# A change to a kernel

A Trainium2 kernel in Tile. Each change is traced through the code before it is run; then its result is given, and at the end why.

## The inputs

From the reference program:

~~~python
D_MODEL = 2048
BATCH = 1
SEQ = 512
DEPTH = 1
D_MIX = D_MODEL
D_RNN = D_MIX // 2
RNN_BLOCKS = 16
RNN_BLOCK = D_RNN // RNN_BLOCKS
CONV_WIDTH = 4
LRU_C = 8.0
MLA_HEADS = 8
QK_NOPE = 128
QK_ROPE = 64
V_HEAD = 128
D_ATT = MLA_HEADS * V_HEAD
Q_LORA = 512
KV_LORA = 512
ROPE_THETA = 10000.0
Q_BLOCK = 128
EPS = 1e-6
IN_SPLITS = (D_RNN, D_RNN, Q_LORA, KV_LORA, QK_ROPE, D_ATT)
D_IN = D_RNN + D_RNN + Q_LORA + KV_LORA + QK_ROPE + D_ATT
ADA_SCALE = 0.5
kernel_name = "hymba_rglru_mla_adaln_layer"
_drawn_inputs = setup_inputs
def setup_inputs(seed: int = 0) -> dict:
    key = jax.random.key(seed)
    ks = jax.random.split(key, 24)
    f32 = jnp.float32
    nrm = lambda k, shape, s: jax.random.normal(k, shape, f32) * s
    gain = lambda k, n: 1.0 + 0.02 * jax.random.normal(k, (DEPTH, n), f32)
    x = jax.random.normal(ks[0], (BATCH, SEQ, D_MODEL), f32)
    c = jax.random.normal(ks[1], (BATCH, D_MODEL), f32)
    offsets = jax.random.randint(ks[2], (BATCH, 1), 0, 1024, dtype=jnp.int32)
    positions = offsets + jnp.arange(SEQ, dtype=jnp.int32)[None, :]
    u = jax.random.uniform(ks[3], (DEPTH, D_RNN), f32, 0.9, 0.999)
    sl = u ** (1.0 / LRU_C)
    lru_lambda = jnp.log(sl) - jnp.log1p(-sl)
    return {
        "x": x,
        "c": c,
        "positions": positions,
        "w_ada": nrm(ks[4], (DEPTH, D_MODEL, 3 * D_MODEL), ADA_SCALE * D_MODEL ** -0.5),
        "b_ada": nrm(ks[5], (DEPTH, 3 * D_MODEL), 0.01),
        "w_in": nrm(ks[6], (DEPTH, D_MODEL, D_IN), D_MODEL ** -0.5),
        "conv_w": nrm(ks[7], (DEPTH, CONV_WIDTH, D_RNN), CONV_WIDTH ** -0.5),
        "conv_b": nrm(ks[8], (DEPTH, D_RNN), 0.01),
        "w_rg_a": nrm(ks[9], (DEPTH, RNN_BLOCKS, RNN_BLOCK, RNN_BLOCK), RNN_BLOCK ** -0.5),
        "b_rg_a": nrm(ks[10], (DEPTH, D_RNN), 0.01),
        "w_rg_x": nrm(ks[11], (DEPTH, RNN_BLOCKS, RNN_BLOCK, RNN_BLOCK), RNN_BLOCK ** -0.5),
        "b_rg_x": nrm(ks[12], (DEPTH, D_RNN), 0.01),
        "lru_lambda": lru_lambda,
        "q_a_norm": gain(ks[13], Q_LORA),
        "w_uq": nrm(ks[14], (DEPTH, Q_LORA, MLA_HEADS * (QK_NOPE + QK_ROPE)), Q_LORA ** -0.5),
        "kv_a_norm": gain(ks[15], KV_LORA),
        "w_ukv": nrm(ks[16], (DEPTH, KV_LORA, MLA_HEADS * (QK_NOPE + V_HEAD)), KV_LORA ** -0.5),
        "q_norm_nope": gain(ks[17], QK_NOPE),
        "q_norm_rope": gain(ks[18], QK_ROPE),
        "k_norm_nope": gain(ks[19], QK_NOPE),
        "k_norm_rope": gain(ks[20], QK_ROPE),
        "w_out": nrm(ks[21], (DEPTH, D_MIX, D_MODEL), D_MIX ** -0.5),
    }
def setup_inputs(seed=0):
    import zlib
    import numpy as np
    out = dict(_drawn_inputs(seed))
    spreads = {}
    factors = {'b_ada': 5.21,
     'conv_b': 8.0,
     'b_rg_a': 200.0,
     'b_rg_x': 64.0,
     'q_a_norm': 8.0,
     'w_uq': 3.6,
     'kv_a_norm': 8.0,
     'q_norm_nope': 8.0,
     'q_norm_rope': 8.0,
     'k_norm_nope': 8.0,
     'k_norm_rope': 8.0}
    for name, (base, spread) in spreads.items():
        noise = np.random.default_rng([zlib.crc32(name.encode()), seed]).standard_normal(out[name].shape)
        drawn = base * np.exp(spread * noise) if base else spread * noise
        out[name] = __import__('jax').numpy.asarray(drawn.astype(out[name].dtype))
    for name, factor in factors.items():
        out[name] = (out[name] * factor).astype(out[name].dtype)
    return out
~~~

## The kernel

This version passes the check below. Parts that the changes do not touch are left out, as marked.

~~~python
import itertools
import math
from contextlib import ExitStack, nullcontext
import numpy as np
import concourse.bass as bass
import concourse.bacc as bacc
import concourse.tile as tile
from concourse import mybir
from concourse.bass_utils import run_bass_kernel_spmd
F32 = mybir.dt.float32
F32R = mybir.dt.float32r
BF16 = mybir.dt.bfloat16
I32 = mybir.dt.int32
AF = mybir.ActivationFunctionType
ALU = mybir.AluOpType
AX = mybir.AxisListType
P = 128
S = 512
D = 2048
NK = D // P
NT = S // P
CHUNKS = ((0, 2), (2, 3), (5, 4), (9, 7))
EPS = 1e-6
MLA_H = 8
WIDE = (3, 2, 2)
NARROW = (3, 3, 3)
NPRE = 1
NPOST = 2
NF = 8
GROUP = (4, 2, 2, 1)
MORDER = tuple(range(8)) + tuple(range(20, 24)) + tuple(range(16, 20)) + tuple(range(8, 16)) + tuple(range(24, 32))
TK = (7, 10, 10, 10, 10)
GSTART = 22
NB0 = 0
NB1 = 1
P0 = 8
XA = 4
SETUP = (1, 2)
NACC = 6
GAHEAD = 5
GRATE = 1.7
BANKS = dict(u=(0, 1), f=(2,), sc=(4, 5), tp=(6,), op=(6,), tq=(7,), oa=(2, 3, 0, 1, 7, 4, 5, 6))
QUOTA = (13, 6, 5, 6, 10)
MAGIC = 12582912.0
C_BADA, C_CW, C_CB, C_BA, C_BX, C_LAM, C_QA, C_KVA, NVEC = 0, 48, 80, 88, 96, 104, 112, 116, 120
R_QN, R_KN, R_QR, R_KR, R_IF, R_ID, R_MK, NROW = 0, 128, 256, 320, 384, 416, 544, 672
TWO_PI = 2.0 * math.pi
def _cut(v, q):
    return round(v / q) * q
P1C = _cut(TWO_PI, 2.0 ** -9)
P2C = _cut(TWO_PI - P1C, 2.0 ** -21)
P3C = TWO_PI - P1C - P2C
def _mod2pi(v):
    return v - round(v / TWO_PI) * TWO_PI
C20, C8 = _mod2pi(2.0 ** 20), _mod2pi(256.0)
C20H, C8H = _cut(C20, 2.0 ** -9), _cut(C8, 2.0 ** -9)
INV_FREQ = np.array([
# ... lines 58 to 66 left out
def body(ctx, nc, tc, a):
    V, G, A, PE, DMA = nc.vector, nc.gpsimd, nc.scalar, nc.tensor, nc.sync
    last_tab = [None]
    def act(out, in_, func, **kw):
        return A.activation(out=out, in_=in_, func=func, **kw)
    def tab(out, in_, func, **kw):
        if last_tab[0] is None:
            i = act(out, in_, func, **kw)
        else:
            with tc.issue_after(last_tab[0]):
                i = act(out, in_, func, **kw)
        last_tab[0] = i.ins if hasattr(i, "ins") else i
        return i
    def stt(out, in0, scalar, in1, op0, op1, **kw):
        return V.scalar_tensor_tensor(out=out, in0=in0, scalar=scalar, in1=in1, op0=op0, op1=op1, **kw)
    mark = [None]
    def behind():
        return tc.issue_after(mark[0]) if mark[0] is not None else nullcontext()
    def ins_of(i):
        return i.ins if hasattr(i, "ins") else i
    def ts(o, i, s1, s2, o0, o1=None):
        if s2 is None:
            return V.tensor_scalar(out=o, in0=i, scalar1=s1, scalar2=None, op0=o0)
        return V.tensor_scalar(out=o, in0=i, scalar1=s1, scalar2=s2, op0=o0, op1=o1)
    def tt(o, x, y, op):
        return V.tensor_tensor(out=o, in0=x, in1=y, op=op)
    def split(hi, lo, src):
        act(hi, src, AF.Copy)
        tt(lo, src, hi.bitcast(F32), ALU.subtract)
    def mm(out, lhsT, rhs, start, stop, **kw):
        PE.matmul(out=out, lhsT=lhsT, rhs=rhs, start=start, stop=stop, **kw)
    def mm3(out, wh, wl, xh, xl, start, stop, **kw):
        mm(out, wh, xh, start, False, **kw)
        mm(out, wh, xl, False, False, **kw)
        mm(out, wl, xh, False, stop, **kw)
    def cols(i):
        return slice(i * P, (i + 1) * P)
    def mm_hi(out, wh, c0, xs, start):
        for i, (xh, xl) in enumerate(xs):
            mm(out, wh[:, cols(c0 + i)], xh, start and i == 0, False)
            mm(out, wh[:, cols(c0 + i)], xl, False, False)
    def mm_lo(out, wl, c0, xs, stop):
        for i, (xh, _) in enumerate(xs):
            mm(out, wl[:, cols(c0 + i)], xh, False, stop and i == len(xs) - 1)
    def mm3s(out, wh, wl, xs, start, stop):
        mm_hi(out, wh, 0, xs, start)
        mm_lo(out, wl, 0, xs, stop)
    def run(gen):
        for _ in gen:
            pass
    ctx.enter_context(tc.manual_schedule(engines={mybir.EngineType.SP}))
    cst = ctx.enter_context(tc.tile_pool(name="cst", bufs=1))
    pj = ctx.enter_context(tc.tile_pool(name="pj", bufs=1))
    big = ctx.enter_context(tc.tile_pool(name="big", bufs=1))
    psp = ctx.enter_context(tc.tile_pool(name="psp", bufs=1, space=bass.MemoryType.PSUM))
    wctx = ExitStack()
    WT = ("wraw", "whi", "wlo")
    wpool = [[wctx.enter_context(tc.tile_pool(name=t, bufs=1)) for t in WT], 2 * S, WIDE]
    p1ctx = ExitStack()
    p1 = p1ctx.enter_context(tc.tile_pool(name="p1", bufs=1))
    cyc = {}
    def banks(**kinds):
        for kind, lst in kinds.items():
            cyc[kind] = itertools.cycle(lst)
    def bank(kind, name):
        return psp.tile([P, S], F32, tag=f"b{next(cyc[kind])}", name=name)
    banks(mm=(0, 1, 2, 3, 4, 5), aux=(6, 7))
    def pjt(n, dt=F32, name=None):
        return pj.tile([P, S], dt, tag=f"pj{n}", name=name or f"pj{n}")
    def bigt(n, name, dt=F32):
        return big.tile([P, 2, S], dt, tag=f"B{n}", name=name)
    raws = itertools.cycle((None, None, None, 16, 17))
    def wtile(tag, name, dt=F32R):
        pools, n, bufs = wpool
        i = WT.index(tag)
        return pools[i].tile([P, n], dt, tag=tag, name=name, bufs=bufs[i])
    def wraw():
        n = next(raws) if wpool[1] > S and extra_raw[0] else None
        return wtile("wraw", "wraw", F32) if n is None else bigt(n, "wraw").rearrange("p k s -> p (k s)")
    extra_raw = [True]
    def wload(src, n):
        raw = wraw()
        DMA.dma_start(out=raw[:, :n], in_=src)
        hi, lo = wtile("whi", "whi"), wtile("wlo", "wlo")
        split(hi[:, :n], lo[:, :n], raw[:, :n])
        return hi, lo
    NB = 18
    vec = cst.tile([P, NVEC], F32, name="vec")
    row = cst.tile([P, NROW], F32, name="row")
    pos_i = p1.tile([P, NT], I32, name="pos_i")
    ident = row[:, R_ID:R_ID + P]
    ident_b = cst.tile([P, P], BF16, name="ident_b")
    mask_b = cst.tile([P, P], BF16, name="mask_b")
    ones = cst.tile([P, P], F32, name="ones")
    mhalf = cst.tile([P, 8], F32, name="mhalf")
    mod = cst.tile([P, 48], F32, name="mod")
    modh = cst.tile([P, 48], F32, name="modh")
    rl = cst.tile([P, 2, 2, NT], F32, name="rl")
    qtab = cst.tile([P, 2, NT, 64], F32, name="qtab")
    ktab = pjt(33, F32, "ktab").rearrange("p (f i c) -> p f i c", f=2, i=NT)
    sp8 = cst.tile([P, 8], F32, name="sp8")
    nsp8 = cst.tile([P, 8], F32, name="nsp8")
    kst_h = cst.tile([P, S], F32R, name="kst_h")
    kst_l = cst.tile([P, S], F32R, name="kst_l")
    crow = bigt(15, "crow")
    crow2 = bigt(14, "crow2")
    for i, t in enumerate((crow, crow2)):
        DMA.dma_start(out=t[0:1], in_=a["c"][:, i * 1024:(i + 1) * 1024])
    V.memset(ones, 1.0)
    G.memset(mhalf, -0.5)
    def rsq(out, ss, scale, n):
        G.tensor_scalar(out=out, in0=ss, scalar1=scale, scalar2=EPS, op0=ALU.mult, op1=ALU.add)
        G.tensor_tensor(out=out, in0=out, in1=mhalf[:, :n], op=ALU.pow)
    cb = p1.tile([P, 4, S], F32, name="cb")
    for q in range(4):
        cb_ps = bank("mm", "cb_ps")
        mm(cb_ps, ones[0:1, :], (crow, crow2)[q // 2][0:1, q % 2], True, True)
        tab(cb[:, q], cb_ps, AF.Silu)
    xt = {}
    xn = [0]
    def xslot(name):
        n = xn[0]
        xn[0] += 1
        return pjt((36, 37, 34, 35)[n % 4], F32, name)
    def xload(k, keep=False):
        xt[k] = pjt(34 + k, F32, f"x{k}") if keep else xslot(f"x{k}")
        DMA.dma_start(out=xt[k], in_=a["x"][k])
    an = [0]
    ttr_last = [None]
    def ttr(t, cv, j, first, last):
        with behind():
            ttr_last[0] = V.tensor_tensor_reduce(
                out=t, in0=t, in1=cv, op0=ALU.mult, op1=ALU.add, scale=1.0,
                scalar=vec[:, C_BADA + j:C_BADA + j + 1] if first else modh[:, j:j + 1],
                accum_out=(mod if last else modh)[:, j:j + 1])
    def ada(j, parts=1):
        t = p1.tile([P, 4, S], F32, tag="ada", name="ada", bufs=3)
        w = 4 // parts
        for n in range(parts):
            c = slice(n * w, (n + 1) * w)
            DMA.dma_start(out=t[:, c], in_=a["ada"][j][:, n * w * S:(n + 1) * w * S].rearrange("p (k s) -> p k s", k=w))
            ttr(t[:, c], cb[:, c], j, n == 0, n == parts - 1)
            yield
    def ada_late(j, cbt, ring):
        for hf in range(2):
            t = bigt(ring[an[0] % len(ring)], "ada")
            an[0] += 1
            DMA.dma_start(out=t, in_=a["ada"][j][:, hf * 1024:(hf + 1) * 1024].rearrange("p (k s) -> p k s", k=2))
            ttr(t, cbt[hf], j, hf == 0, hf == 1)
            yield
    def setup_rope():
        rt = bigt(12, "rt").rearrange("p k s -> p (k s)")
        tmp = lambda nm: rt[:, "abcde".index(nm) * P:("abcde".index(nm) + 1) * P]
        posf = p1.tile([P, NT], F32, tag="posf", name="posf")
        V.tensor_copy(out=posf, in_=pos_i)
        ang, nn, n2, xx, kk = tmp("a"), tmp("b"), tmp("c"), tmp("d"), tmp("e")
        for i in range(NT):
            ts(ang[:, i * 32:(i + 1) * 32], row[:, R_IF:R_IF + 32], posf[:, i:i + 1], None, ALU.mult)
        def rnd(o, i, s):
            ts(o, i, s, MAGIC, ALU.mult, ALU.add)
            ts(o, o, -MAGIC, None, ALU.add)
        def fma(o, i, s, o2):
            stt(o, i, s, o2, ALU.mult, ALU.add)
        rnd(nn, ang, 1.0 / 256.0)
        fma(ang, nn, -256.0, ang)
        rnd(n2, nn, 1.0 / 4096.0)
        fma(nn, n2, -4096.0, nn)
        ts(xx, n2, C20H, None, ALU.mult)
        fma(xx, nn, C8H, xx)
        rnd(kk, xx, 1.0 / TWO_PI)
        for c in (P1C, P2C, P3C):
            fma(xx, kk, -c, xx)
        fma(xx, n2, C20 - C20H, xx)
        fma(xx, nn, C8 - C8H, xx)
        rnd(kk, ang, 1.0 / TWO_PI)
        for c in (P1C, P2C, P3C):
            fma(ang, kk, -c, ang)
        tt(xx, xx, ang, ALU.add)
        rnd(kk, xx, 1.0 / TWO_PI)
        for c in (P1C, P2C, P3C):
            fma(xx, kk, -c, xx)
        ts(xx, xx, 3.1415925, -3.1415925, ALU.min, ALU.max)
        sn, cs = nn, n2
        tab(sn, xx, AF.Sin)
        tab(cs, xx, AF.Sin, scale=0.5)
        tt(cs, cs, cs, ALU.mult)
        ts(cs, cs, -2.0, 1.0, ALU.mult, ALU.add)
        sm = (128 + 64) ** -0.5
        ts(row[:, R_QN:R_QN + P], row[:, R_QN:R_QN + P], sm, None, ALU.mult)
        ts(row[:, R_QR:R_QR + 64], row[:, R_QR:R_QR + 64], sm, None, ALU.mult)
        for t, g0 in ((qtab, R_QR), (ktab, R_KR)):
            for f, sc in enumerate((cs, sn)):
                for hf in range(2):
                    gv = row[:, g0 + 32 * hf:g0 + 32 * hf + 32].rearrange("p (o c) -> p o c", o=1)
                    tt(t[:, f, :, 32 * hf:32 * hf + 32], sc.rearrange("p (i c) -> p i c", i=NT),
                       gv.broadcast_to([P, NT, 32]), ALU.mult)
        V.tensor_copy(out=ident_b, in_=ident)
        V.tensor_copy(out=mask_b, in_=row[:, R_MK:R_MK + P])
    def setup_sp():
        lam = vec[:, C_LAM:C_LAM + 8]
        tmp = lambda nm: p1.tile([P, 8], F32, tag="sp" + nm, name="sp" + nm)
        ab, s, y, y2, acc, rc = (tmp(x) for x in "abcdef")
        act(ab, lam, AF.Abs)
        tab(s, ab, AF.Sigmoid, scale=-1.0)
        ts(rc, s, -1.0, 2.0, ALU.mult, ALU.add)
        V.reciprocal(out=rc, in_=rc)
        tt(y, s, rc, ALU.mult)
        tt(y2, y, y, ALU.mult)
        V.memset(acc, 1.0 / 17.0)
        for kx in range(7, -1, -1):
            tt(acc, acc, y2, ALU.mult)
            ts(acc, acc, 1.0 / (2 * kx + 1), None, ALU.add)
        tt(acc, acc, y, ALU.mult)
        ts(rc, lam, -1.0, 0.0, ALU.mult, ALU.max)
        ts(rc, rc, 8.0, None, ALU.mult)
        stt(sp8, acc, 16.0, rc, ALU.mult, ALU.add)
        ts(nsp8, sp8, -1.0, None, ALU.mult)
    ss8 = p1.tile([P, 8], F32, name="ss8")
    sqj = bigt(13, "sqj").rearrange("p k s -> p (k s)")
    def xsq(i):
        for j in range(2):
            t = bigt(2 + 2 * i + j, "xtok").rearrange("p k s -> p (k s)")
            DMA.dma_start(out=t, in_=a["xtok"][i][:, j * 1024:(j + 1) * 1024])
            act(sqj, t, AF.Square, accum_out=ss8[:, j * 4 + i:j * 4 + i + 1])
            if j == 0:
                for k in range(KT0):
                    PE.transpose(xps[k][:, i * P:(i + 1) * P], t[:, k * P:(k + 1) * P], ident)
    hh, hl = {}, {}
    ada0 = [ada(16, 2), ada(0, 2)]
    KT0 = CHUNKS[0][1]
    DMA.dma_start(out=ident, in_=a["row"][:, R_ID:R_ID + P])
    xps = [bank("aux", "xps") for k in range(KT0)]
    for i in range(NT + 1):
        if i == XA:
            DMA.dma_start(out=vec, in_=a["vec"])
            ts(vec[:, 16:32], vec[:, 16:32], 1.0, None, ALU.add)
            run(ada0[0])
        if i < NT:
            xsq(i)
    for k in range(KT0):
        xt[k] = pjt(34 + k, F32, f"x{k}")
        V.tensor_copy(out=xt[k], in_=xps[k])
    rx = p1.tile([P, NT], F32, name="rx")
    G.tensor_tensor(out=rx, in0=ss8[:, 0:4], in1=ss8[:, 4:8], op=ALU.add)
    rsq(rx, rx, 1.0 / D, NT)
    rb_ps = bank("aux", "rb_ps")
    for i in range(NT):
        mm(rb_ps[:, i * P:(i + 1) * P], rx[:, i:i + 1].broadcast_to([P, P]), ident, True, True)
    rb = p1.tile([P, S], F32, tag="rb", name="rb")
    act(rb, rb_ps, AF.Copy)
    def make_h(k):
        if k >= CHUNKS[0][1]:
            xload(k)
            G.tensor_tensor(out=xt[k], in0=xt[k], in1=rb, op=ALU.mult)
        parts = 2 if k < KT0 else 1
        if k:
            yield from ada(16 + k, parts)
        yield from ada0[1] if k == 0 else ada(k, parts)
        x = xt[k]
        t = bigt(k, f"h{k}", F32R)
        hh[k], hl[k] = t[:, 0], t[:, 1]
        if k < CHUNKS[0][1]:
            stt(x, x, mod[:, 16 + k:17 + k], rb, ALU.mult, ALU.mult)
            ts(hh[k], x, mod[:, k:k + 1], None, ALU.add)
            i = stt(hl[k], x, mod[:, k:k + 1], hh[k].bitcast(F32), ALU.add, ALU.subtract)
            mark[0] = ins_of(i)
        else:
            act(hh[k], x, AF.Identity, scale=mod[:, 16 + k:17 + k], bias=mod[:, k:k + 1])
            act(x, x, AF.Identity, scale=mod[:, 16 + k:17 + k], bias=mod[:, k:k + 1])
            tt(hl[k], x, hh[k].bitcast(F32), ALU.subtract)
    run(make_h(0))
    NG = NF // 4
    wfs = {(k, n): bigt(6 + k * NG + n, "wfs", F32R) for k in range(KT0) for n in range(NG)}
    wfraw = {kn: pjt(16 + i, F32, "wfraw") for i, kn in enumerate(wfs)}
    def wf_load(k, n):
        raw = wfraw[k, n]
        DMA.dma_start(out=raw, in_=a["winf"][k, n])
        act(wfs[k, n][:, 0], raw, AF.Copy)
    def wf_lo(k, n):
        tt(wfs[k, n][:, 1], wfraw[k, n], wfs[k, n][:, 0].bitcast(F32), ALU.subtract)
    for n in range(NG):
        wf_load(0, n)
    los = iter(range(NG))
    for i, _ in enumerate(make_h(1)):
        if i >= NB0:
            with tc.issue_after(ins_of(ttr_last[0])):
                for n in itertools.islice(los, NB1):
                    wf_lo(0, n)
    for n in los:
        with behind():
            wf_lo(0, n)
    for n in range(NG):
        wf_load(1, n)
        with behind():
            wf_lo(1, n)
    DMA.dma_start(out=row[:, :R_ID], in_=a["row"][:, :R_ID])
    DMA.dma_start(out=row[:, R_MK:], in_=a["row"][:, R_MK:])
    DMA.dma_start(out=pos_i, in_=a["pos"])
    XR, GR, QC, KVC, GA, KR = 0, 8, 16, 20, 24, 32
    slot = {m: pjt(m) for m in range(33)}
    NCH = len(CHUNKS)
    def evac(ci, m, ps):
        if ci == 0:
            act(slot[m], ps, AF.Copy)
        else:
            tt(slot[m], ps, slot[m], ALU.add)
    def hs(ci):
        k0, kc = CHUNKS[ci]
        return [(hh[k], hl[k]) for k in range(k0, k0 + kc)]
    def proj_group(ci, g):
        kc, G = CHUNKS[ci][1], GROUP[ci]
        ms = MORDER[g * G:(g + 1) * G]
        wh, wl = wload(a[f"win{ci}"][g], G * kc * P)
        ps = [bank("mm", "pp") for _ in ms]
        for i in range(G):
            mm_hi(ps[i], wh, i * kc, hs(ci), True)
        for i, m in enumerate(ms):
            mm_lo(ps[i], wl, i * kc, hs(ci), True)
            evac(ci, m, ps[i])
    def proj_last(n, kind, parts):
        ps = bank(kind, "pp")
        kc = CHUNKS[LC][1]
        for k0, k1 in parts:
            wh, wl = wload(a[f"win{LC}"][n, :, k0 * P:k1 * P], (k1 - k0) * P)
            mm3s(ps, wh, wl, hs(LC)[k0:k1], k0 == 0, k1 == kc)
            if k1 == kc:
                evac(LC, MORDER[n], ps)
            yield
    def proj_first(ms):
        k0, kc = CHUNKS[0]
        ps = [bank("mm" if n < 6 else "aux", "pp") for n, m in enumerate(ms)]
        for k in range(k0, k0 + kc):
            for i, (w, h) in enumerate(((0, hh), (0, hl), (1, hh))):
                for n, m in enumerate(ms):
                    mm(ps[n], wfs[k, n // 4][:, w, (n % 4) * P:(n % 4 + 1) * P], h[k], k == k0 and i == 0, k == k0 + kc - 1 and i == 2)
        for n, m in enumerate(ms):
            evac(0, m, ps[n])
    def proj_kr(ci):
        k0, kc = CHUNKS[ci]
        ps = bank("mm", "pk")
        raw = wraw()
        DMA.dma_start(out=raw[:, :kc * 64], in_=a[f"wkr{ci}"])
        hl_ = wtile("whi", "wkhl")
        w3 = hl_[:, :kc * P].rearrange("p (k h c) -> p k h c", k=kc, h=2)
        r3 = raw[:, :kc * 64].rearrange("p (k c) -> p k c", k=kc)
        act(w3[:, :, 0], r3, AF.Copy)
        tt(w3[:, :, 1], r3, w3[:, :, 0].bitcast(F32), ALU.subtract)
        for i, (h, l) in enumerate(hs(ci)):
            mm(ps, hl_[:, cols(i)], h, i == 0, False)
            mm(ps, hl_[:, cols(i)], l, False, i == kc - 1)
        evac(ci, KR, ps)
    LC = NCH - 1
    for ci in range(LC):
        nk0, nkc = CHUNKS[ci + 1]
        hgen = itertools.chain.from_iterable(make_h(k) for k in range(nk0, nk0 + nkc))
        done = 0
        ng = 32 // GROUP[ci]
        g0 = NF // GROUP[ci] if ci == 0 else 0
        if ci == 0:
            proj_first(MORDER[:NF])
        for g in range(g0, ng):
            while done < 2 * nkc * (g + 1 - g0) // (ng - 1 - g0):
                next(hgen, None)
                done += 1
            if g == (g0 + ng) // 2:
                proj_kr(ci)
            proj_group(ci, g)
            if ci == SETUP[0] and g == SETUP[1]:
                with behind():
                    setup_rope()
            if ci == SETUP[0] and g == SETUP[1] + 3:
                setup_sp()
        run(hgen)
    p1ctx.close()
    extra_raw[0] = False
    rgctx = ExitStack()
    rg = rgctx.enter_context(tc.tile_pool(name="rg", bufs=1))
    LK0 = CHUNKS[-1][0]
    FREE = list(range(LK0)) + list(range(16, NB))
    kvt = [bigt(FREE[i], f"kvt{i}", F32R) for i in range(5)]
    XC = [FREE[5 + i] for i in range(4)]
    AL = [FREE[9 + i] for i in range(2)]
    xcn, aln = [0], [0]
    def half(tags, cnt, cache, name):
        n = cnt[0]
        cnt[0] += 1
        if n % 2 == 0:
            cache[0] = bigt(tags[(n // 2) % len(tags)], name)
        return cache[0][:, n % 2]
    xcc, alc = [None], [None]
    def tmp(name):
        return rg.tile([P, S], F32, tag="t", name=name, bufs=4)
    def rg_conv(m):
        w = lambda t: vec[:, C_CW + 8 * t + m:C_CW + 8 * t + m + 1]
        x = slot[XR + m]
        xc = half(XC, xcn, xcc, "xc")
        act(xc, x, AF.Identity, scale=w(3), bias=vec[:, C_CB + m:C_CB + m + 1])
        for s in (1, 2, 3):
            stt(xc[:, s:S], x[:, 0:S - s], w(3 - s), xc[:, s:S], ALU.mult, ALU.add)
        xs = rg.tile([P, 2, S], F32R, tag="xs", name="xs", bufs=2)
        xh, xl = xs[:, 0], xs[:, 1]
        split(xh, xl, xc)
        raw = rg.tile([P, 256], F32, tag="graw", name="graw", bufs=2)
        DMA.dma_start(out=raw, in_=a["wrg"][m])
        gh = rg.tile([P, 256], F32R, tag="gh", name="gh", bufs=2)
        gl = rg.tile([P, 256], F32R, tag="gl", name="gl", bufs=2)
# ... lines 473 to 477 left out
        tab(x, pr, AF.Sigmoid, bias=vec[:, C_BA + m:C_BA + m + 1])
        ig = tmp("ig")
        tab(ig, pi, AF.Sigmoid, bias=vec[:, C_BX + m:C_BX + m + 1])
        tt(xc, ig, xc, ALU.mult)
        return xc
    def rg_decay(m):
        r = slot[XR + m]
        al = half(AL, aln, alc, "al")
        tab(al, r, AF.Exp, scale=nsp8[:, m:m + 1])
        tab(r, r, AF.Tanh, scale=sp8[:, m:m + 1])
        a2 = tmp("a2")
        act(a2, al, AF.Square)
        stt(r, a2, 1.0, r, ALU.add, ALU.mult)
        return al
    def rg_scan(m, xc, al):
        r = slot[XR + m]
        tab(r, r, AF.Sqrt)
        tt(xc, r, xc, ALU.mult)
        V.tensor_tensor_scan(out=r, data0=al, data1=xc, initial=0.0, op0=ALU.mult, op1=ALU.add)
    def lat_stat(sq0, j, src):
        if j == 0:
            act(sq0, src, AF.Square)
            return
        sq = tmp("lsq")
        act(sq, src, AF.Square)
        tt(sq0, sq0, sq, ALU.add)
        if j == 3:
            ps = bank("aux", "lps")
            for i in range(NT):
                mm(ps[:, i:i + 1], sq0[:, i * P:(i + 1) * P], ones[:, 0:1], True, True)
            return ps
    def lat_fin(ps, which):
        ss = cst.tile([P, NT], F32, name=f"ls{which}")
        V.tensor_copy(out=ss, in_=ps[:, 0:NT])
        rsq(rl[:, which, 0, :], ss, 1.0 / 512.0, NT)
        tt(rl[:, which, 1, :], rl[:, which, 0, :], rl[:, which, 0, :], ALU.mult)
    def lat_split(hi, lo, src, gcol):
        act(hi, src, AF.Copy, scale=vec[:, gcol:gcol + 1])
        stt(lo, src, vec[:, gcol:gcol + 1], hi.bitcast(F32), ALU.mult, ALU.subtract)
# ... lines 517 to 521 left out
    def latent(m, base, which, hi, lo, gcol, cache=[None]):
        j = m - base
        if j == 0:
            cache[0] = rg.tile([P, S], F32, tag="lacc", name="lacc")
        lps = lat_stat(cache[0], j, slot[m])
        if j:
            hi[j] = pjt(m - 1, F32R, f"lat{m}")
        lat_split(hi[j], lo[j], slot[m], gcol + j)
        if j == 3:
            lat_fin(lps, which)
    def do_kr():
        tp = bank("aux", "krt")
        for i in range(NT):
            PE.transpose(tp[:, i * P:(i + 1) * P], slot[KR][:, i * P:(i + 1) * P], ident)
        t4 = tmp("kr4")
        act(t4, tp, AF.Copy)
        v4 = t4.rearrange("p (i h c) -> p i h c", i=NT, h=2)
        k_ = tmp("k_")
        k3 = k_[:, 0:256].rearrange("p (i c) -> p i c", i=NT)
        tt(k3, v4[:, :, 0], v4[:, :, 1], ALU.add)
        q3 = k_[:, 256:512].rearrange("p (i c) -> p i c", i=NT)
        act(q3, k3, AF.Square)
        sk = cst.tile([P, NT], F32, name="sk")
        V.tensor_reduce(out=sk, in_=q3, axis=AX.X, op=ALU.add)
        rsq(sk, sk, 1.0 / 64.0, NT)
        tt(k3, k3, sk.rearrange("p (i o) -> p i o", o=1).broadcast_to([P, NT, 64]), ALU.mult)
        ab = tmp("kab")
        A_ = ab[:, 0:256].rearrange("p (i c) -> p i c", i=NT)
        B_ = ab[:, 256:512].rearrange("p (i c) -> p i c", i=NT)
        tt(A_, k3, ktab[:, 0], ALU.mult)
        tt(B_, k3, ktab[:, 1], ALU.mult)
        tt(k3[:, :, 0:32], A_[:, :, 0:32], B_[:, :, 32:64], ALU.subtract)
        tt(k3[:, :, 32:64], B_[:, :, 0:32], A_[:, :, 32:64], ALU.add)
        eh = rg.tile([P, NT, 64], F32R, tag="eh", name="eh")
        act(eh, k3, AF.Copy)
        for dst in (kst_h, kst_l):
            tp = bank("aux", "ktp")
            e = tmp("ke").rearrange("p (i d c) -> p i d c", i=NT, d=2)
            for d in range(2):
                if dst is kst_h:
                    V.tensor_copy(out=e[:, :, d], in_=eh.bitcast(F32))
                else:
                    tt(e[:, :, d], k3, eh.bitcast(F32), ALU.subtract)
            for i in range(NT):
                PE.transpose(tp[:, i * P:(i + 1) * P], e[:, i].rearrange("p d c -> p (d c)"), ident)
            act(dst, tp, AF.Copy)
    yh, yl = {}, {}
    def fin_gr(m):
        yt = tmp("yt")
        tt(yt, slot[XR + m], slot[GR + m], ALU.mult)
        yh[m] = pjt(XR + m, F32R, f"yh{m}")
        yl[m] = pjt(GR + m, F32R, f"yl{m}")
        split(yh[m], yl[m], yt)
    banks(mm=(0, 1, 2, 3), aux=(4, 5, 6, 7))
    xcs, als = {}, {}
    for n, m in enumerate(MORDER[:24]):
        run(proj_last(n, "mm", ((0, 7),)))
        if n == 16:
            proj_kr(LC)
            do_kr()
        if n in (19, 23):
            for m in range(n - 19, n - 15):
                tab(slot[GR + m], slot[GR + m], AF.Silu)
            for m in range(n - 19, n - 15):
                fin_gr(m)
        if n in (4, 5):
            for t in (2 * n - 8, 2 * n - 7):
# ... lines 589 to 610 left out
    wpool[:] = [[ctx.enter_context(tc.tile_pool(name=t + "n", bufs=1)) for t in WT], S, NARROW]
    p3ctx = ExitStack()
    p3 = p3ctx.enter_context(tc.tile_pool(name="p3", bufs=1))
    HT = FREE[5:]
    banks(**BANKS)
    KT, QT = HT[0:3], HT[3:6]
    grp = {}
    def produce(g):
# ... lines 619 to 621 left out
        qp = [p3.tile([P, S], F32R, tag=f"qp{(2 * g + d) % 3}", name="qp") for d in range(2)]
# ... lines 623 to 638 left out
        def nope(pb, which, grow, dst):
            kt = [p3.tile([P, S], F32, tag="kt", name="kt", bufs=2) for _ in range(2)]
            s = p3.tile([P, 2, 4], F32, tag="hs", name="hs", bufs=2)
            for u in range(2):
                act(kt[u], pb[u], AF.Copy)
            for u in range(2):
                for q in range(4):
                    jk = p3.tile([P, P], BF16, tag="jk", name="jk")
# ... lines 647 to 668 left out
        def val(pb):
            for i in range(NT):
                for d in range(2):
                    c0 = (i % 2) * 256 + d * P
                    act(vt4[d][:, i], pb[i // 2][:, c0:c0 + P], AF.Copy, scale=rl[:, 0, 0, i:i + 1])
            yield
        def qpe():
# ... lines 676 to 680 left out
            qs = p3.tile([P, S], F32, tag="qa", name="qs")
# ... lines 682 to 686 left out
            o = p3.tile([P, S], F32, tag="qb", name="qo")
            act(o, tp, AF.Square)
            s = p3.tile([P, 8], F32, tag="hs8", name="hs8")
# ... lines 690 to 698 left out
            B_ = p3.tile([P, S], F32, tag="qa", name="qB")
# ... lines 700 to 706 left out
            oh = p3.tile([P, NT, 2, 64], F32R, tag="oh", name="oh", bufs=1)
            act(oh, o4, AF.Copy)
            yield
            for h in range(2):
                e = p3.tile([P, NT, 2, 64], F32, tag="qa", name="qe")
# ... lines 712 to 732 left out
    def attend(g):
        kT, qT, qp, vt4 = grp[g]
        for hd in range(2):
            h = 2 * g + hd
            PT = p3.tile([P, NT, S], F32, tag="PT", name="PT")
            def block(i):
# ... lines 739 to 747 left out
                nm = p3.tile([P, 1], F32, tag="nm", name="nm", bufs=4)
                sm = p3.tile([P, 1], F32, tag="sm", name="sm", bufs=4)
                V.tensor_reduce(out=nm, in_=sp[:, :n], axis=AX.X, op=ALU.max, negate=True)
                pr = p3.tile([P, S], F32, tag="pr", name="pr", bufs=2)
# ... lines 752 to 761 left out
            def pv():
# ... lines 763 to 766 left out
                yt = p3.tile([P, S], F32, tag="yt", name="yt")
# ... lines 768 to 771 left out
                (tab if h == MLA_H - 1 else act)(yh[8 + h], yt, AF.Copy)
                tt(yl[8 + h], yt, yh[8 + h].bitcast(F32), ALU.subtract)
                yield
            for i in range(NT):
                b = block(i)
                next(b)
                pipe.append(b)
                yield
            p = pv()
            next(p)
            pipe.append(p)
            yield
    YS = [QC + 3, KVC + 3, KR, 33, 34, KVC, KVC + 1, KVC + 2]
    ops = {}
    HV = [slice(0, S // 2), slice(S // 2, S)]
    def oproj(m, k0, k1, first, last, kind="oa"):
        halves = m == order[-1]
        if first:
            if halves:
                for i in range(2):
                    ops[m, i] = bank(kind, "oa")
            else:
                ops[m] = bank(kind, "oa")
        wh, wl = wload(a["wout"][m][:, k0 * P:k1 * P], (k1 - k0) * P)
        xs = [(yh[k], yl[k]) for k in range(k0, k1)]
        if halves:
            for i, t in enumerate(HV):
                mm3s(ops[m, i][:, t], wh, wl, [(xh[:, t], xl[:, t]) for xh, xl in xs], first, last)
        else:
            mm3s(ops[m], wh, wl, xs, first, last)
    cb2, acc = [], {}
    AT = list(range(LK0, 16))
    def load_c():
        for i in range(2):
            t = bigt(AT[5 + i], f"cbo{i}")
            DMA.dma_start(out=t, in_=a["c"].broadcast_to([P, D])[:, i * 1024:(i + 1) * 1024]
                          .rearrange("p (k s) -> p k s", k=2))
            cb2.append(t)
    silued, half, half3 = set(), set(), set()
    ring = AT[NACC // 2:5]
    order = list(range(NACC, NACC + 4)) + list(range(NACC)) + list(range(NACC + 4, 16))
    agen = itertools.chain.from_iterable(ada_late(32 + m, cb2, ring) for m in order)
    nada = [0]
    def gates(n):
        while nada[0] < min(32, n):
            next(agen)
            nada[0] += 1
    def paced():
        st = 0
        for n, _ in enumerate(fillers()):
            if cb2 and len(half) >= 0 and n >= GSTART:
                st += 1
                gates(int(st * GRATE))
            yield
    def fillers():
        for n, m in enumerate(MORDER[24:]):
            steps = proj_last(24 + n, "f", ((0, 4), (4, 7)))
            next(steps)
            yield
            next(steps)
            if n == 7:
                for mm_ in MORDER[24:]:
                    tab(slot[mm_], slot[mm_], AF.Silu)
                    silued.add(mm_)
            yield
# ... lines 837 to 872 left out
    def advance():
        for g_ in list(pipe):
            try:
                next(g_)
            except StopIteration:
                pipe.remove(g_)
    fill = paced()
    done = [0]
    def ticks(prod, att, n, quota):
# ... lines 882 to 886 left out
        for s in range(n):
            advance()
            want = -(-7 * (s + 1) // n) if prod is not None else 0
            while pc < want:
                next(prod, None)
                pc += 1
            if att is not None:
                next(att, None)
            while done[0] < f0 + quota * (s + 1) // n:
                next(fill, None)
                done[0] += 1
    ticks(produce(0), None, TK[0], QUOTA[0])
    for g in range(4):
        ticks(produce(g + 1) if g < 3 else None, attend(g), TK[g + 1], QUOTA[g + 1])
    while pipe:
        advance()
        next(fill, None)
    run(fill)
    p3ctx.close()
    gates(32)
    XRT = FREE[0:5] + [HT[i] for i in (0, 1, 3)]
    xo = {}
    def oload(mp):
        xo[mp] = bigt(XRT[mp], "xo")
        for d in range(2):
            DMA.dma_start(out=xo[mp][:, d], in_=a["x"][2 * mp + d])
    def ofin(m, ps):
        r = xo[m // 2][:, m % 2]
        for i, t in enumerate(HV if m == order[-1] else [slice(0, S)]):
            stt(r[:, t], (ps if m != order[-1] else ops[m, i])[:, t], mod[:, 32 + m:33 + m], r[:, t], ALU.mult, ALU.add)
            A.dma_start(out=a["out"][m][:, t], in_=r[:, t])
    for n in range(GAHEAD):
        oload(order[2 * n] // 2)
    for m in order[4 + NPRE:4 + NPRE + NPOST]:
        oproj(m, 8, 12, True, False)
        half.add(m)
    for n, m in enumerate(order):
        ks = [(15, 16)] if m in half3 else [(12, 16)] if m in half else [(8, 12), (12, 16)]
        if m not in acc and m not in half:
            ks = [(0, 4), (4, 8)] + ks
        for k0, k1 in ks:
            oproj(m, k0, k1, k0 == 0 or (m in acc and k0 == 8), k1 == 16)
        if n % 2 == 0 and n // 2 + GAHEAD < 8:
            oload(order[2 * (n // 2 + GAHEAD)] // 2)
        if m in acc:
            tt(acc[m], ops[m], acc[m], ALU.add)
            ofin(m, acc[m])
        else:
            ofin(m, ops.get(m))
def _layout(x, c, positions, w_ada, b_ada, w_in, conv_w, conv_b, w_rg_a, b_rg_a, w_rg_x, b_rg_x, lru_lambda,
            q_a_norm, w_uq, kv_a_norm, w_ukv, q_norm_nope, q_norm_rope, k_norm_nope, k_norm_rope, w_out):
    f = np.float32
    con = np.ascontiguousarray
    d = {}
    d["x"] = con(x[0].T).reshape(NK, P, S)
    d["xtok"] = con(x[0]).reshape(NT, P, D)
    d["c"] = con(c).reshape(1, D)
    d["pos"] = con(positions[0].reshape(NT, P).T)
    d["ada"] = con(w_ada[0].T).reshape(48, P, D)
    w = w_in[0]
    cols = np.concatenate([w[:, 0:2048], w[:, 2048:2560], w[:, 2560:3072], w[:, 3136:4160]], axis=1)
    c4 = cols.reshape(NK, P, 32, P)
    c4 = c4[:, :, list(MORDER)]
    for ci, (k0, kc) in enumerate(CHUNKS):
        G = GROUP[ci]
        t = c4[k0:k0 + kc].reshape(kc, P, 32 // G, G, P)
        d[f"win{ci}"] = con(t.transpose(2, 1, 3, 0, 4)).reshape(32 // G, P, G * kc * P)
    kc = CHUNKS[0][1]
    d["winf"] = con(c4[:kc, :, :NF].reshape(kc, P, NF // 4, 4 * P).transpose(0, 2, 1, 3))
    kr4 = w[:, 3072:3136].reshape(NK, P, 64)
    for ci, (k0, kc) in enumerate(CHUNKS):
        d[f"wkr{ci}"] = con(kr4[k0:k0 + kc].transpose(1, 0, 2)).reshape(P, kc * 64)
    g = np.zeros((8, P, 2, P), f)
    for m in range(8):
        for gi, wr in enumerate((w_rg_a[0], w_rg_x[0])):
            for b in range(2):
                g[m, b * 64:(b + 1) * 64, gi, b * 64:(b + 1) * 64] = wr[2 * m + b]
    d["wrg"] = g.reshape(8, P, 256)
    uk = w_ukv[0].reshape(2, 2, P, 4, 2, 2, P)
    t = uk.transpose(3, 0, 2, 1, 5, 4, 6)
    d["wuk"] = con(t[:, :, :, :, 0].transpose(0, 2, 1, 3, 4, 5)).reshape(4, P, 1024)
    d["wuv"] = con(t[:, :, :, :, 1].transpose(0, 2, 1, 3, 4, 5)).reshape(4, P, 1024)
    uq = w_uq[0].reshape(2, 2, P, 4, 2, 192).transpose(3, 0, 2, 1, 4, 5)
    d["wqn"] = con(uq[..., 0:128].transpose(0, 2, 1, 3, 4, 5)).reshape(4, P, 1024)
    uq2 = w_uq[0].reshape(4, P, 4, 2, 192).transpose(2, 1, 0, 3, 4)
    d["wqp"] = con(uq2[..., 128:192]).reshape(4, P, 512)
    d["wout"] = con(w_out[0].reshape(16, P, 16, P).transpose(2, 1, 0, 3)).reshape(16, P, 2048)
    v = np.zeros((P, NVEC), f)
    v[:, 0:48] = b_ada[0].reshape(48, P).T
    v[:, C_CW:C_CW + 32] = conv_w[0].reshape(4, 8, P).transpose(2, 0, 1).reshape(P, 32)
    for col, arr in ((C_CB, conv_b), (C_BA, b_rg_a), (C_BX, b_rg_x), (C_LAM, lru_lambda)):
        v[:, col:col + 8] = arr[0].reshape(8, P).T
# ... lines 979 to 989 left out
def kernel(**inputs):
    arrays = _layout(**{k: np.asarray(v) for k, v in inputs.items()})
    nc = bacc.Bacc("TRN2", target_bir_lowering=False, num_devices=1, dynamic_dma_scratch_size=1024)
    a = {k: nc.dram_tensor("in_" + k, v.shape, mybir.dt.from_np(v.dtype), kind="ExternalInput").ap()
         for k, v in arrays.items()}
    a["out"] = nc.dram_tensor("out", (16, P, S), F32, kind="ExternalOutput").ap()
    with tile.TileContext(nc, schedule_with_timeline_sim=True) as tc:
        with ExitStack() as ctx:
            body(ctx, nc, tc, a)
    r = run_bass_kernel_spmd(nc, [{"in_" + k: v for k, v in arrays.items()}], core_ids=[0])
    o = np.asarray(r.results[0]["out"]).reshape(D, S)
    return np.ascontiguousarray(o.T).reshape(1, S, D)
~~~

## The check

Each version is built for the chip and then run in the instruction-level simulator with its race detector on. The run must end, and the outputs must be finite and agree with the reference within bounds. A version can fail by a data race, a semaphore race, a deadlock, NaN or inf, wrong values, a read of memory that it has not written, or a refusal by the build. The simulator fills memory that was never written with NaN and refuses most reads of bytes that still belong to an earlier tile. Tile gives a tile its slot at its first write; tiles of one tag take their slots in the order in which the code first writes them, while other ready work may be reordered; a deadlock over slots is found when the kernel is built.

## Change 1, to the kernel above

~~~diff
--- before.py
+++ after.py
@@ -34,8 +34,9 @@
 NB0 = 0
 NB1 = 1
 P0 = 8
-XA = 4
-SETUP = (1, 2)
+XA = (8, 8)
+SQ0 = (0, 5, 10, 15)
+SETUP = (0, 2)
 NACC = 6
 GAHEAD = 5
 GRATE = 1.7
@@ -153,7 +154,7 @@
     NB = 18
     vec = cst.tile([P, NVEC], F32, name="vec")
     row = cst.tile([P, NROW], F32, name="row")
-    pos_i = p1.tile([P, NT], I32, name="pos_i")
+    pos_i = cst.tile([P, NT], I32, name="pos_i")
     ident = row[:, R_ID:R_ID + P]
     ident_b = cst.tile([P, P], BF16, name="ident_b")
     mask_b = cst.tile([P, P], BF16, name="mask_b")
@@ -168,29 +169,31 @@
     nsp8 = cst.tile([P, 8], F32, name="nsp8")
     kst_h = cst.tile([P, S], F32R, name="kst_h")
     kst_l = cst.tile([P, S], F32R, name="kst_l")
-    crow = bigt(15, "crow")
-    crow2 = bigt(14, "crow2")
-    for i, t in enumerate((crow, crow2)):
-        DMA.dma_start(out=t[0:1], in_=a["c"][:, i * 1024:(i + 1) * 1024])
+    c4 = pjt(20, F32, "c4")[0:4]
+    DMA.dma_start(out=c4, in_=a["c"])
+    id4 = p1.tile([4, 4], F32, name="id4")
+    DMA.dma_start(out=id4, in_=a["row"][0:4, R_ID:R_ID + 4])
     V.memset(ones, 1.0)
     G.memset(mhalf, -0.5)
     def rsq(out, ss, scale, n):
         G.tensor_scalar(out=out, in0=ss, scalar1=scale, scalar2=EPS, op0=ALU.mult, op1=ALU.add)
         G.tensor_tensor(out=out, in0=out, in1=mhalf[:, :n], op=ALU.pow)
     cb = p1.tile([P, 4, S], F32, name="cb")
+    ch, cl = (pjt(21 + i, F32R, f"c4{n}")[0:4] for i, n in enumerate("hl"))
+    sel = pjt(23, F32R, "sel")[0:4].rearrange("p (q o) -> p q o", q=4)
+    V.tensor_copy(out=sel, in_=id4.rearrange("p (q o) -> p q o", o=1).broadcast_to([4, 4, P]))
+    tab(c4, c4, AF.Silu)
+    split(ch, cl, c4)
+    cps = [bank("mm", "cb_ps") for _ in range(4)]
+    for r in (ch, cl):
+        for q in range(4):
+            mm(cps[q], sel[:, q], r, r is ch, r is cl)
     for q in range(4):
-        cb_ps = bank("mm", "cb_ps")
-        mm(cb_ps, ones[0:1, :], (crow, crow2)[q // 2][0:1, q % 2], True, True)
-        tab(cb[:, q], cb_ps, AF.Silu)
+        if q % 2:
+            act(cb[:, q], cps[q], AF.Copy)
+        else:
+            V.tensor_copy(out=cb[:, q], in_=cps[q])
     xt = {}
-    xn = [0]
-    def xslot(name):
-        n = xn[0]
-        xn[0] += 1
-        return pjt((36, 37, 34, 35)[n % 4], F32, name)
-    def xload(k, keep=False):
-        xt[k] = pjt(34 + k, F32, f"x{k}") if keep else xslot(f"x{k}")
-        DMA.dma_start(out=xt[k], in_=a["x"][k])
     an = [0]
     ttr_last = [None]
     def ttr(t, cv, j, first, last):
@@ -215,9 +218,9 @@
             ttr(t, cbt[hf], j, hf == 0, hf == 1)
             yield
     def setup_rope():
-        rt = bigt(12, "rt").rearrange("p k s -> p (k s)")
-        tmp = lambda nm: rt[:, "abcde".index(nm) * P:("abcde".index(nm) + 1) * P]
-        posf = p1.tile([P, NT], F32, tag="posf", name="posf")
+        rt = [pjt(34 + i, F32, f"rt{i}") for i in range(2)]
+        tmp = lambda nm: rt["abcde".index(nm) // 4][:, cols("abcde".index(nm) % 4)]
+        posf = cst.tile([P, NT], F32, name="posf")
         V.tensor_copy(out=posf, in_=pos_i)
         ang, nn, n2, xx, kk = tmp("a"), tmp("b"), tmp("c"), tmp("d"), tmp("e")
         for i in range(NT):
@@ -264,7 +267,7 @@
         V.tensor_copy(out=mask_b, in_=row[:, R_MK:R_MK + P])
     def setup_sp():
         lam = vec[:, C_LAM:C_LAM + 8]
-        tmp = lambda nm: p1.tile([P, 8], F32, tag="sp" + nm, name="sp" + nm)
+        tmp = lambda nm: cst.tile([P, 8], F32, name="sp" + nm)
         ab, s, y, y2, acc, rc = (tmp(x) for x in "abcdef")
         act(ab, lam, AF.Abs)
         tab(s, ab, AF.Sigmoid, scale=-1.0)
@@ -281,43 +284,56 @@
         ts(rc, rc, 8.0, None, ALU.mult)
         stt(sp8, acc, 16.0, rc, ALU.mult, ALU.add)
         ts(nsp8, sp8, -1.0, None, ALU.mult)
-    ss8 = p1.tile([P, 8], F32, name="ss8")
-    sqj = bigt(13, "sqj").rearrange("p k s -> p (k s)")
-    def xsq(i):
-        for j in range(2):
-            t = bigt(2 + 2 * i + j, "xtok").rearrange("p k s -> p (k s)")
-            DMA.dma_start(out=t, in_=a["xtok"][i][:, j * 1024:(j + 1) * 1024])
-            act(sqj, t, AF.Square, accum_out=ss8[:, j * 4 + i:j * 4 + i + 1])
-            if j == 0:
-                for k in range(KT0):
-                    PE.transpose(xps[k][:, i * P:(i + 1) * P], t[:, k * P:(k + 1) * P], ident)
     hh, hl = {}, {}
+    KT0 = CHUNKS[0][1]
     ada0 = [ada(16, 2), ada(0, 2)]
-    KT0 = CHUNKS[0][1]
+    ss_ps = bank("aux", "ss_ps")
+    def xload(i):
+        if i in (0, 7):
+            for d in range(2):
+                xt[2 * i + d] = pjt((34, 36)[i // 7] + d, F32, f"x{2 * i + d}")
+                DMA.dma_start(out=xt[2 * i + d], in_=a["xp"][i][:, d * S:(d + 1) * S])
+        else:
+            t = bigt(8 + i, "xp")
+            DMA.dma_start(out=t, in_=a["xp"][i].rearrange("p (d s) -> p d s", d=2))
+            xt[2 * i], xt[2 * i + 1] = t[:, 0], t[:, 1]
+    sums = [None]
+    def xsq(k):
+        sq = pjt(28 + SQ0.index(k) if k in SQ0 else 24 + k % 4, F32, "sq")
+        act(sq, xt[k], AF.Square)
+        if k in SQ0:
+            sums[0] = sq
+        else:
+            tt(sums[0], sums[0], sq, ALU.add)
+        if k + 1 in SQ0 or k == NK - 1:
+            for i in range(NT):
+                mm(ss_ps[:, i:i + 1], sums[0][:, cols(i)], ones[:, 0:1], k < SQ0[1] and i == 0, k == NK - 1,
+                   skip_group_check=True)
     DMA.dma_start(out=ident, in_=a["row"][:, R_ID:R_ID + P])
-    xps = [bank("aux", "xps") for k in range(KT0)]
-    for i in range(NT + 1):
-        if i == XA:
-            DMA.dma_start(out=vec, in_=a["vec"])
-            ts(vec[:, 16:32], vec[:, 16:32], 1.0, None, ALU.add)
+    DMA.dma_start(out=vec, in_=a["vec"])
+    ts(vec[:, 16:32], vec[:, 16:32], 1.0, None, ALU.add)
+    tab(ones[:, 1:2], ones[:, 0:1], AF.Sqrt)
+    for i in range(NK // 2):
+        if i == XA[0]:
             run(ada0[0])
-        if i < NT:
-            xsq(i)
-    for k in range(KT0):
-        xt[k] = pjt(34 + k, F32, f"x{k}")
-        V.tensor_copy(out=xt[k], in_=xps[k])
-    rx = p1.tile([P, NT], F32, name="rx")
-    G.tensor_tensor(out=rx, in0=ss8[:, 0:4], in1=ss8[:, 4:8], op=ALU.add)
-    rsq(rx, rx, 1.0 / D, NT)
+        if i == XA[1]:
+            next(ada0[1])
+        xload(i)
+        for d in range(2):
+            xsq(2 * i + d)
+    vx, yx, tx, rx = (p1.tile([P, NT], F32, name=n) for n in ("vx", "yx", "tx", "rx"))
+    ts(vx, ss_ps[:, 0:NT], 1.0 / D, EPS, ALU.mult, ALU.add)
+    V.reciprocal(out=tx, in_=vx)
+    tab(yx, tx, AF.Sqrt)
+    tt(tx, yx, yx, ALU.mult)
+    stt(tx, tx, -0.5, vx, ALU.mult, ALU.mult)
+    stt(rx, tx, 1.5, yx, ALU.add, ALU.mult)
     rb_ps = bank("aux", "rb_ps")
     for i in range(NT):
-        mm(rb_ps[:, i * P:(i + 1) * P], rx[:, i:i + 1].broadcast_to([P, P]), ident, True, True)
+        mm(rb_ps[:, cols(i)], rx[:, i:i + 1].broadcast_to([P, P]), ident, True, True)
     rb = p1.tile([P, S], F32, tag="rb", name="rb")
     act(rb, rb_ps, AF.Copy)
     def make_h(k):
-        if k >= CHUNKS[0][1]:
-            xload(k)
-            G.tensor_tensor(out=xt[k], in0=xt[k], in1=rb, op=ALU.mult)
         parts = 2 if k < KT0 else 1
         if k:
             yield from ada(16 + k, parts)
@@ -325,18 +341,17 @@
         x = xt[k]
         t = bigt(k, f"h{k}", F32R)
         hh[k], hl[k] = t[:, 0], t[:, 1]
-        if k < CHUNKS[0][1]:
-            stt(x, x, mod[:, 16 + k:17 + k], rb, ALU.mult, ALU.mult)
+        stt(x, x, mod[:, 16 + k:17 + k], rb_ps if k < 1 else rb, ALU.mult, ALU.mult)
+        if k < KT0:
             ts(hh[k], x, mod[:, k:k + 1], None, ALU.add)
-            i = stt(hl[k], x, mod[:, k:k + 1], hh[k].bitcast(F32), ALU.add, ALU.subtract)
+        else:
+            act(hh[k], x, AF.Identity, bias=mod[:, k:k + 1])
+        i = stt(hl[k], x, mod[:, k:k + 1], hh[k].bitcast(F32), ALU.add, ALU.subtract)
+        if k < KT0:
             mark[0] = ins_of(i)
-        else:
-            act(hh[k], x, AF.Identity, scale=mod[:, 16 + k:17 + k], bias=mod[:, k:k + 1])
-            act(x, x, AF.Identity, scale=mod[:, 16 + k:17 + k], bias=mod[:, k:k + 1])
-            tt(hl[k], x, hh[k].bitcast(F32), ALU.subtract)
     run(make_h(0))
     NG = NF // 4
-    wfs = {(k, n): bigt(6 + k * NG + n, "wfs", F32R) for k in range(KT0) for n in range(NG)}
+    wfs = {(k, n): bigt(4 + k * NG + n, "wfs", F32R) for k in range(KT0) for n in range(NG)}
     wfraw = {kn: pjt(16 + i, F32, "wfraw") for i, kn in enumerate(wfs)}
     def wf_load(k, n):
         raw = wfraw[k, n]
@@ -431,11 +446,6 @@
             if g == (g0 + ng) // 2:
                 proj_kr(ci)
             proj_group(ci, g)
-            if ci == SETUP[0] and g == SETUP[1]:
-                with behind():
-                    setup_rope()
-            if ci == SETUP[0] and g == SETUP[1] + 3:
-                setup_sp()
         run(hgen)
     p1ctx.close()
     extra_raw[0] = False
@@ -576,6 +586,10 @@
     xcs, als = {}, {}
     for n, m in enumerate(MORDER[:24]):
         run(proj_last(n, "mm", ((0, 7),)))
+        if n == SETUP[0]:
+            setup_rope()
+        if n == SETUP[1]:
+            setup_sp()
         if n == 16:
             proj_kr(LC)
             do_kr()
@@ -804,8 +818,7 @@
     def load_c():
         for i in range(2):
             t = bigt(AT[5 + i], f"cbo{i}")
-            DMA.dma_start(out=t, in_=a["c"].broadcast_to([P, D])[:, i * 1024:(i + 1) * 1024]
-                          .rearrange("p (k s) -> p k s", k=2))
+            DMA.dma_start(out=t, in_=a["c"][2 * i:2 * i + 2].rearrange("(o k) s -> o k s", o=1).broadcast_to([P, 2, S]))
             cb2.append(t)
     silued, half, half3 = set(), set(), set()
     ring = AT[NACC // 2:5]
@@ -908,8 +921,7 @@
     xo = {}
     def oload(mp):
         xo[mp] = bigt(XRT[mp], "xo")
-        for d in range(2):
-            DMA.dma_start(out=xo[mp][:, d], in_=a["x"][2 * mp + d])
+        DMA.dma_start(out=xo[mp], in_=a["xp"][mp].rearrange("p (d s) -> p d s", d=2))
     def ofin(m, ps):
         r = xo[m // 2][:, m % 2]
         for i, t in enumerate(HV if m == order[-1] else [slice(0, S)]):
@@ -938,9 +950,8 @@
     f = np.float32
     con = np.ascontiguousarray
     d = {}
-    d["x"] = con(x[0].T).reshape(NK, P, S)
-    d["xtok"] = con(x[0]).reshape(NT, P, D)
-    d["c"] = con(c).reshape(1, D)
+    d["xp"] = con(x[0].T.reshape(8, 2, P, S).transpose(0, 2, 1, 3)).reshape(8, P, 2 * S)
+    d["c"] = con(c).reshape(4, S)
     d["pos"] = con(positions[0].reshape(NT, P).T)
     d["ada"] = con(w_ada[0].T).reshape(48, P, D)
     w = w_in[0]
~~~

### Trace

1. The diff, hunk by hunk.
 - Constants: `XA = (8, 8)`, a new `SQ0 = (0, 5, 10, 15)`, and `SETUP = (0, 2)`.
 - `pos_i` moves from `p1` to `cst`.
 - `c` becomes a [4, 512] tile in tag pj20. There is a new `id4`, with `ch`/`cl`/`sel` in pj21–23 and four `cps` banks. Silu now runs before the broadcast.
 - `xslot` and the old `xload` go.
 - `setup_rope` scratch moves from B12 to pj34/35. `posf` and the `sp*` tiles go to `cst`.
 - The sum of squares now comes from feature-major tiles: x in pj34–37 and B9–B14, squares in pj24–31, sums in `ss_ps`.
 - `rx` is computed by reciprocal, Sqrt and a Newton step. `make_h` loses the load and the G multiply, and reads `rb_ps` for k = 0.
 - `wfs` moves from tags 6–9 to 4–7.
 - The setup calls move into the last projection loop. `load_c`, `oload` and `_layout` follow the new arrays.

2. c broadcast. `sel[:, q]` is [4, 128], with ones in row q and zeros elsewhere, copied from `id4`, which a DMA writes from the identity columns. `mm(cps[q], sel[:, q], r, r is ch, r is cl)` contracts K = 4. For q = 0, out[o, s] = ch[0, s] + cl[0, s] = silu(c)[s], and q = 3 gives row 3. Each bank opens with `ch` and closes with `cl`, in banks 0–3. Only partitions 0–3 of pj20–23 are written and only those are read. The later `slot[20..23]` are first written in `evac`, after these. This is sound.

3. xp layout. `x[0].T.reshape(8, 2, P, S).transpose(0, 2, 1, 3)` puts chunk 2i+d at columns d*512. `xload(0)` fills pj34/35, `xload(3)` fills B11 with chunks 6 and 7, and `xload(7)` fills pj36/37. `oload` reads the same order.

4. Does `ss_ps` accumulate correctly with one start? The matmuls come at k = 4, 9, 14 and 15. At k = 4, i = 0, start is true; the Trainium skill's PSUM page says this clears the bits of the whole bank over the quadrants written. Columns 1–3 then have clear bits and overwrite. At k = 9, 14 and 15 start is false (k < 5 fails), so all four columns add. `sums` restarts at k = 0, 5, 10 and 15, so every chunk is counted once. The line `k < SQ0[1] and i == 0` closes this.

5. The Newton step: tx = 1/v, yx = sqrt(tx), tx = -0.5·yx²·v, rx = (tx + 1.5)·yx, which is 1/sqrt(v) refined. Each operation has at most one PSUM input.

6. Who writes the adaLN columns? `make_h(0)` executes `stt(x, x, mod[:, 16 + k:17 + k], rb_ps if k < 1 else rb, ...)`, so it reads column 16 of `mod`. Columns of `mod` are written only by `accum_out=(mod if last else modh)[:, j:j + 1]` in `ttr`. For j = 16 the only generator is `ada0[0] = ada(16, 2)`.
 In `make_h`, `if k: yield from ada(16 + k, parts)` skips k = 0; for k = 1 to 15 it covers columns 17 to 31. The k = 0 branch drains `ada0[1]`, which is j = 0. `ada_late` covers 32 to 47.
 So column 16 depends on `run(ada0[0])`.

7. When does `run(ada0[0])` execute? It sits under `for i in range(NK // 2):` and `if i == XA[0]:`. NK = 2048 // 128 = 16, so the range is 0 to 7, while XA[0] = 8. First trip: 0 == 8 is false. Middle trip: 4 == 8 is false. Last trip: 7 == 8 is false. The loop ends with the call never made.
 The old loop was `range(NT + 1)` with XA = 4, so its last trip, i = 4, did run it, with `if i < NT` guarding the loads. The new loop has neither the extra trip nor a call after it.
 `next(ada0[1])` under XA[1] = 8 is skipped too, but that is harmless: `make_h(0)` runs both of its parts.

8. What does the read return? `mod` is one `cst` tile with no memset. Its first write is column 0, by `ada0[1]`, just before the stt. Columns 16's bytes were never written and no earlier tile held them, so they carry the simulator's NaN fill. The stt multiplies by that scalar, so x0 becomes NaN in all 512 columns. `ts(hh[0], ...)` and `hl[0]` take it over, and `proj_first` contracts over k = 0 in every output. This does not depend on the schedule: no instruction writing that column exists.
 The earlier `ts(vec[:, 16:32], vec[:, 16:32], 1.0, ...)` prepares only the bias, which would have entered through `ttr`.

9. The remaining places. `h9` to `h14` reuse B9 to B14, but xp1 (chunks 2 and 3) ends with `make_h(3)`, and xp6 (12 and 13) ends before `make_h(14)`. `wfs` in B4–B7 is read by `proj_first` before `h4` is made.
 Banks: `ss_ps` is 6 and `rb_ps` is 7; `proj_first` takes 6 and 7 afterwards.
 Phase-one space: pj 38·2048 = 77824, big 18·4096 = 73728, weights 28672, p1 about 34976, cst about 11232 over the printed tiles. The sum is 226432, against 229376 − 1024 = 228352, and is about 96 more than before.

10. Moved setup. `setup_rope` runs at n = 0, before `do_kr` at n = 16 reads `ktab`; pj34/35 are free since x0 and x1 ended. `setup_sp` at n = 2 must precede `rg_decay`, whose calls are in left-out lines; no guess is made. `load_c` views two rows as [1, 2, 512] broadcast to [P, 2, S], the old order.

11. Weighing. One fault is certain: the loop stops at i = 7, so column 16 of `mod` is read without ever being written. No other step found a fault. The cause is an unwritten read, and no earlier tile held these bytes of `mod`, so no stale-tile refusal applies. The simulator shows it as NaN entering x0 and h0 on the way. The forecast is a NaN failure at the first `make_h(0)` arithmetic, with the unwritten-read label as the close alternative.

Verdict before the run: it produces NaN or inf (chance of passing: 3 in 100).

### Result

The version read memory that it had not written, or went out of bounds.

~~~text
RuntimeError: Attempt to read data for sbuf tensor mod_88 (id: 13) accessed memory that's uninitialized
~~~

## Trying a fix

Steps 6 to 8 found this fault. The tensor `mod_88` in the message is the tile `mod`, whose column 16 only `run(ada0[0])` writes. `XA = (8, 8)` needs a trip i = 8. A ninth trip without loads supplies it and serves both entries.

~~~diff
--- before.py
+++ after.py
@@ -314,12 +314,13 @@
     ts(vec[:, 16:32], vec[:, 16:32], 1.0, None, ALU.add)
     tab(ones[:, 1:2], ones[:, 0:1], AF.Sqrt)
-    for i in range(NK // 2):
+    for i in range(NK // 2 + 1):
         if i == XA[0]:
             run(ada0[0])
         if i == XA[1]:
             next(ada0[1])
-        xload(i)
-        for d in range(2):
-            xsq(2 * i + d)
+        if i < NK // 2:
+            xload(i)
+            for d in range(2):
+                xsq(2 * i + d)
     vx, yx, tx, rx = (p1.tile([P, NT], F32, name=n) for n in ("vx", "yx", "tx", "rx"))
     ts(vx, ss_ps[:, 0:NT], 1.0 / D, EPS, ALU.mult, ALU.add)
~~~

Trip 8 runs both parts of j = 16 after `vec` is loaded, so column 16 of `mod` is written before `make_h(0)` reads it. It also runs part one of j = 0, and `make_h(0)` resumes at part two. The guard keeps `xload` at eight calls. The two `ada` tiles fit the three buffers and no space is added. The remaining risk is a second fault hidden behind the first, perhaps in the moved setup or the new c broadcast. Chance of passing: 87 in 100.

The patched version passed the check.

The pass confirms that no other fault shows in the check once `run(ada0[0])` is reached; the patched version was not run on a chip. The patch cures the fault, as column 16 of `mod` is computed again. It gives up no part of the change and keeps the `XA` setting in use. A call of `run(ada0[0])` after the loop would be another place. The moved setup hunks were not run alone, so they are not proven singly.

## Why change 1 failed

The rule that decides the case is in the message: the simulator refuses most reads of SBUF bytes that nothing wrote, this read of `mod` among them. Before the change, the loop `range(NT + 1)` with XA = 4 reached i = 4 and so made the call, and `if i < NT` guarded the load.

A chip would be harmed too (not run): the scale of feature chunk 0 is never computed, so whatever the bytes hold is used.

The trace in hindsight. The cause was right, but the forecast manner was not: it named NaN, and the simulator refused the read. Steps 6 and 7 decided it.

Step 8 is false in "so x0 becomes NaN": the read of `mod` was refused, so no such product was reported. Step 11 is false in "The simulator shows it as NaN entering x0 and h0": the message says uninitialized memory.

Step 10 left the `rg_decay` calls open because their lines are left out. The first result stops too early to settle them; the pass of the patched version clears the remaining changes for the check only.

To carry over. When a loop's bound changes and a one-time call sits under an index test inside it, compare the test's constant with the last index, and find who else writes what that call produced.
